# A change to a kernel

A Trainium2 kernel in raw Bass. Each change is traced through the code before it is run; then its result is given, and at the end why.

## The inputs

From the reference program:

~~~python
D_MODEL = 2048
BATCH = 1
SEQ = 256
DEPTH = 2
N_META = 16
GRID_W = 64
EPS = 1e-6
NA_HEADS = 8
NA_DIM = 128
NA_WIDTH = NA_HEADS * NA_DIM
WIN_H = 8
WIN_W = 16
NA_QB = 16
NA_KSPAN = NA_QB + WIN_W
ML_HEADS = 4
ML_QK = 128
ML_V = 256
ML_QK_WIDTH = ML_HEADS * ML_QK
ML_WIDTH = ML_HEADS * ML_V
ML_CHUNK = 64
MIX_WIDTH = NA_WIDTH + ML_WIDTH
EVEN_SIZES = (NA_WIDTH, NA_WIDTH, NA_WIDTH, ML_QK_WIDTH, ML_QK_WIDTH, ML_WIDTH, ML_WIDTH, 4 * ML_HEADS)
EVEN_IN = 3 * NA_WIDTH + 2 * ML_QK_WIDTH + 2 * ML_WIDTH + 4 * ML_HEADS
GLA_HEADS = 4
GLA_DK = 256
GLA_DV = 512
GLA_KW = GLA_HEADS * GLA_DK
GLA_VW = GLA_HEADS * GLA_DV
GLA_RANK = 16
GLA_TAU = 16.0
GLA_CHUNK = 64
ODD_SIZES = (GLA_KW, GLA_KW, GLA_VW, GLA_VW, GLA_RANK, GLA_RANK)
ODD_IN = 2 * GLA_KW + 2 * GLA_VW + 2 * GLA_RANK
D_FF = 5632
CONV_W = 3
N_EVEN = (DEPTH + 1) // 2
N_ODD = DEPTH // 2
kernel_name = 'hybrid_natten_mlstm_gla_encoder'
_drawn_inputs = setup_inputs
def setup_inputs(seed: int = 0) -> dict:
    key = jax.random.key(seed)
    ks = jax.random.split(key, 24)
    nrm = lambda kk, shape, scale: jax.random.normal(kk, shape, jnp.float32) * scale
    gain = lambda kk, shape: 1.0 + nrm(kk, shape, 0.02)
    f_bias = jnp.linspace(3.0, 6.0, ML_HEADS, dtype=jnp.float32)
    zeros_h = jnp.zeros((ML_HEADS,), jnp.float32)
    gate_offset = jnp.concatenate([zeros_h, f_bias, zeros_h, f_bias])
    return {
        'x': nrm(ks[0], (BATCH, SEQ, D_MODEL), 1.0),
        'meta_tokens': nrm(ks[1], (N_META, D_MODEL), 1.0),
        'norm_mix': gain(ks[2], (DEPTH, D_MODEL)),
        'norm_ffn': gain(ks[3], (DEPTH, D_MODEL)),
        'ab_w_in': nrm(ks[4], (N_EVEN, D_MODEL, EVEN_IN), D_MODEL ** -0.5),
        'ab_gate_bias': nrm(ks[5], (N_EVEN, 4 * ML_HEADS), 0.01) + gate_offset,
        'ab_q_gain': gain(ks[6], (N_EVEN, NA_DIM)),
        'ab_k_gain': gain(ks[7], (N_EVEN, NA_DIM)),
        'ab_rel_bias': nrm(ks[8], (N_EVEN, NA_HEADS, 2 * WIN_H - 1, 2 * WIN_W - 1), 0.02),
        'ab_ml_gain': gain(ks[9], (N_EVEN, ML_WIDTH)),
        'ab_w_out': nrm(ks[10], (N_EVEN, MIX_WIDTH, D_MODEL), MIX_WIDTH ** -0.5),
        'c_w_in': nrm(ks[11], (N_ODD, D_MODEL, ODD_IN), D_MODEL ** -0.5),
        'c_gate_up': nrm(ks[12], (N_ODD, 2, GLA_RANK, GLA_KW), GLA_RANK ** -0.5),
        'c_gate_bias': nrm(ks[13], (N_ODD, 2, GLA_KW), 0.1),
        'c_head_gain': gain(ks[14], (N_ODD, GLA_VW)),
        'c_w_out': nrm(ks[15], (N_ODD, GLA_VW, D_MODEL), GLA_VW ** -0.5),
        'ffn_w_up': nrm(ks[16], (DEPTH, D_MODEL, 2 * D_FF), D_MODEL ** -0.5),
        'ffn_conv_w': nrm(ks[17], (DEPTH, CONV_W, 2 * D_FF), CONV_W ** -0.5),
        'ffn_conv_b': nrm(ks[18], (DEPTH, 2 * D_FF), 0.01),
        'ffn_w_down': nrm(ks[19], (DEPTH, D_FF, D_MODEL), D_FF ** -0.5),
    }
def setup_inputs(seed=0):
    import zlib
    import numpy as np
    out = dict(_drawn_inputs(seed))
    spreads = {}
    factors = {'ab_q_gain': 8.0,
     'ab_k_gain': 8.0,
     'ab_rel_bias': 49.058,
     'ab_ml_gain': 5.2,
     'c_gate_bias': 2.868,
     'c_head_gain': 19.691,
     'ffn_conv_b': 5.145,
     'norm_ffn': 4.345}
    for name, (base, spread) in spreads.items():
        noise = np.random.default_rng([zlib.crc32(name.encode()), seed]).standard_normal(out[name].shape)
        drawn = base * np.exp(spread * noise) if base else spread * noise
        out[name] = __import__('jax').numpy.asarray(drawn.astype(out[name].dtype))
    for name, factor in factors.items():
        out[name] = (out[name] * factor).astype(out[name].dtype)
    return out
~~~

## The kernel

This version passes the check below. Parts that the changes do not touch are left out, as marked.

~~~python
import numpy as np
import concourse.bass as bass
from concourse import mybir
from contextlib import ExitStack
F32 = mybir.dt.float32
F32R = mybir.dt.float32r
BF16 = mybir.dt.bfloat16
U16 = mybir.dt.uint16
ALU = mybir.AluOpType
ACT = mybir.ActivationFunctionType
AX = mybir.AxisListType
P = 128
D = 2048
KT = D // P
SEQ, META = 256, 16
# ... lines 16 to 19 left out
GRID_W, WIN_W, WIN_H, ROWS = 64, 16, 8, SEQ // 64
# ... lines 21 to 55 left out
def build(nc, x, meta_tokens, norm_mix, norm_ffn, ab_w_in, ab_gate_bias, ab_q_gain, ab_k_gain,
# ... lines 57 to 93 left out
    for g, before in zip(gemms[1:], gemms):
# ... lines 95 to 99 left out
    with ctx:
# ... lines 101 to 109 left out
        act_hi = sb("act_hi", [P, KT, 2, T // 2], F32R)
        act_lo = sb("act_lo", [P, KT, 2, T // 2], F32R)
        raw = sb("raw", [P, 4, 4 * 256])
        w_hi = sb("w_hi", [P, 4, 4 * 256], F32R)
        w_lo = sb("w_lo", [P, 4, 4 * 256], F32R)
        ident = sb("ident", [P, P])
# ... lines 116 to 128 left out
        TB = T * 4
# ... lines 130 to 133 left out
        M = zone + 48 * TB + 3 * D * 4
# ... lines 135 to 189 left out
        kc = sb("kc", [P, 2, 2, T], at=M + 14 * TB)
# ... lines 191 to 199 left out
        tok_m = sb("tok_m", [P, 2, P], at=zone + 16 * TB)
        meta_g = sb("meta_g", [P, KT, META], at=zone + 24 * TB)
# ... lines 202 to 204 left out
        stage = sb("stage", [P, 9, P], at=M)
        ostage = sb("ostage", [P, 2, D], at=zone + 48 * TB)
        ostage_b = sb("ostage_b", [P, 256], at=zone + 48 * TB + 2 * D * 4)
        ps = ctx.enter_context(nc.psum_tensor("ps", [P, 8, 512], F32))
        pm = [ps[:, 4 + b, :] for b in range(4)]
        names = {}
        def S(name):
            if name not in names:
# ... lines 213 to 219 stand in the diff
            na_scores na_biased na_max na_exp na_norm na_ptdone na_ptcopied na_pv na_stored mask_done tail_added
            last_used last_added out_last sel_copied row_high row_split gup_high gup_split tail_rhigh tail_rsplit v_low ml_ptlow na_ptlow gl_ah gl_al
            nm_scores nm_max nm_exp nm_norm nm_ptdone nm_ptcopied
            pads ml_forget ml_input ml_c ml_cbk ml_ln ml_nm ml_en ml_cols ml_colc ml_cb ml_scores ml_x_done ml_w_done ml_pn ml_used
            ml_ptdone ml_ptcopied ml_pv ml_stored ml_normed ml_made po_sq po_sum po_ss po_rt po_gate
            gu_mm gu_x gu_neg gu_ln gu_min b_done gl_kc gl_km gl_up gl_g gl_cp gl_pv gl_stored
            lmask_done qv_mask_done out_done out_evac out_sent sel_done""".split()
        for n in all_sems:
            S(n)
        def bcast(ap, n, at=1):
            dims = [list(v) for v in ap.ap]
            dims.insert(at, [0, n])
            return bass.AP(ap.tensor, ap.offset, dims)
        def parted(ap):
            dims = [list(v) for v in ap.ap]
            step, n = dims.pop()
            return bass.AP(ap.tensor, ap.offset, dims + [[step, 2], [2 * step, n // 2]])
        def strided(ap, dims):
            return bass.AP(ap.tensor, ap.offset, [list(ap.ap[0])] + dims)
# ... lines 239 to 254 left out
        def total_of(ap, l, right):
# ... lines 256 to 262 left out
            return bass.AP(v.tensor, v.offset, dims)
# ... lines 264 to 268 left out
        def merged(hd, i):
            return kc[:, merges.index((hd, i)) % 2, :, :] if (hd, i) in merges else left_of(hd, "k")
        def woven(hd, j, t0, n, H):
# ... lines 272 to 274 left out
            return bass.AP(proj_all, x0, dims if H == 1 else dims + [[1, H]])
# ... lines 276 to 290 left out
        def before(t, table):
            return sum((len(v) if isinstance(v, tuple) else 1) for q, v in table.items() if q < t)
        NORM_V = [V_MIX, V_FFN, V_MIX + KT, V_FFN + KT]
        NORM_READY = [0, 32, 48, 80]
        NORM_EARLY = [0, 8, 12, 8]
# ... lines 296 to 304 stand in the diff
        ROW_LO = 32
        EVEN_VT = {17: ((0, 0), (1, 1)), 18: ((2, 0), (3, 1)), 28: ((4, 1),), 29: ((5, 1),), 30: ((6, 1),), 31: ((7, 1),),
                   78: ((8, 0), (9, 1)), 87: ((10, 3),), 88: ((11, 3),), 89: ((12, 3),), 95: ((13, 3),), 97: ((14, 3),), 99: ((15, 3),)}
        CB0 = 10
# ... lines 309 to 327 left out
        def closing(g, i, grp):
            return g["name"] == "down12" and isinstance(i, int) and i == g["iters"] - 1 and grp == 1
# ... lines 330 to 336 left out
        def _(sp):
            def fetch(g, i, s, wait=True):
                n = g["w"].shape[1]
                grp, c = s // g["gs"], s % g["gs"]
                kc = g["ks"][c]
                if wait:
                    sp.wait_ge(S("split_done"), (i + g["it0"]) * 8 + (s - 3))
                row = (g["row0"] + sum(g["ks"][:c])) * P
                if g["evac"] == "conv":
                    off, step = g["col0"] + grp * D_FF, 256
                else:
                    off, step = g["col0"] + grp * 256, g["ng"] * 256
                src = bass.AP(g["w"].tensor, g["w"].offset + row * n + off + i * step,
# ... lines 350 to 367 stand in the diff
            for v, n in ((norm_ffn, 32), (ab_ml_gain, 8), (c_head_gain, 16), (ab_q_gain, 1), (ab_k_gain, 1), (c_gate_bias, 16)):
                sp.dma_start(stage[at:at + n, 8, :], bass.AP(v.tensor, v.offset, [[P, n], [1, P]])).then_inc(S("param_in"), 16)
                at += n
            for s in range(4, 8):
                fetch(gemms[0], 0, s)
                if s >= 6:
                    for m in range(4 * (s - 6), 4 * (s - 5)):
                        layer, tap = m // 4, m % 4
                        v = ffn_conv_w[layer, tap] if tap < 3 else ffn_conv_b[layer]
                        sp.dma_start(stage[0:2 * FT, m, :], v.rearrange("(m p) -> m p", p=P)).then_inc(S("conv_in"), 16)
            for g in gemms:
                with sp.Fori(1 if g["it0"] == 0 else 0, g["iters"]) as i:
                    for s in range(8):
                        fetch(g, i, s)
            for n, (b, c0, cn) in enumerate(OUT_PARTS[:9]):
                sp.wait_ge(S("out_evac"), n + 1)
                sp.dma_start(out[0, b * P:(b + 1) * P, c0:c0 + cn], ostage[:, b, c0:c0 + cn]).then_inc(S("out_sent"), 16)
            sp.wait_ge(S("out_sent"), 16 * 10)
        @block.gpsimd
        def _(pool):
            chain = Chain(pool, S("pool_chain"))
            g_ = nc.gpsimd
            chain.link(g_.memset(ident[:, :], 0.0))
            g_.affine_select(out=ident[:, :], in_=ident[:, :], compare_op=ALU.not_equal, fill=1.0, base=0,
                             pattern=[[-1, P]], channel_multiplier=1).then_inc(S("const_done"), 1)
            pool.wait_ge(S("act_ready"), KT)
# ... lines 394 to 401 left out
            pool.wait_ge(S("par_evac"), 2)
# ... lines 403 to 411 left out
            def v_low(n, v):
                pool.wait_ge(S("vt_copied"), n + 1)
                c = VT_COL[n]
                g_.tensor_tensor(v_r[32:32 + META, c:c + P], v[:, n % 2, :], v_r[0:META, c:c + P].bitcast(F32),
                                 ALU.subtract).then_inc(S("v_low"), 1)
                pool.wait_ge(S("v_low"), n + 1)
            for t in range(QK_FIRST):
# ... lines 419 to 421 left out
                if hd is not None:
                    pool.wait_ge(S("ml_ptcopied"), 3 * hd + 3)
                    g_.tensor_tensor(ml_ptr[64:64 + META, :], ml_raw[:, :], ml_ptr[0:META, :].bitcast(F32),
                                     ALU.subtract).then_inc(S("ml_ptlow"), 1)
# ... lines 426 to 453 left out
            for t in range(META0, EVEN_TICKS):
# ... lines 455 to 458 left out
                if t in WEIGH_AT:
# ... lines 460 to 463 left out
                    g_.tensor_tensor(pt_r[64:64 + META, hd % 2, :], pt_raw[:, hd % 2, :], pt_r[0:META, hd % 2, :].bitcast(F32),
                                     ALU.subtract).then_inc(S("na_ptlow"), 1)
# ... lines 466 to 486 left out
            g_.tensor_scalar(qv_mask[:, 2:4], ident[0:META, META - 2:META], 2.0, None, ALU.mult)
            g_.tensor_copy(qv_mask[:, 4:5], ident[0:META, META - 1:META])
            g_.tensor_copy(qv_mask[:, 5:6], ident[0:META, META - 2:META - 1]).then_inc(S("qv_mask_done"), 1)
            for t in range(GL_TICKS):
                for n in GL_VT.get(t - 1, ()):
                    v_low(16 + n, vm)
                if t in AT_SPLIT:
                    hd = AT_SPLIT[t]
                    pool.wait_ge(S("gl_ah"), hd + 1)
                    g_.tensor_tensor(at_r[64:64 + META, Q0:T], at_m[0:META, hd % 2, Q0:T], at_r[0:META, Q0:T].bitcast(F32),
                                     ALU.subtract).then_inc(S("gl_al"), 1)
# ... lines 498 to 502 left out
                a, b = bc[:, 0, 2 * hd:2 * hd + 2, Q0:T], bc[:, 1, 2 * hd:2 * hd + 2, Q0:T]
                chain.link(g_.tensor_tensor(a, a, b, ALU.add))
                g_.tensor_tensor(a[:, 0, :], a[:, 0, :], a[:, 1, :], ALU.add).then_inc(S("po_sum"), 1)
        @block.scalar
# ... lines 507 to 513 stand in the diff
                              [[w.shape[1], P], [w.shape[1] * P, KT], [1, n]])).then_inc(S(arrived), 16)
            def load_more(q):
                if q == 0:
                    act.dma_start(gate_b[:, :], ab_gate_bias.rearrange("a g -> g a")).then_inc(S("tail_in"), 16)
                    load_tail(ab_w_in[0], AB_COLS, GATES, 0, "tail_in")
                elif q == 4:
                    load_tail(c_w_in[0], C_COLS, LRS, GATES, "c_tail_in")
            def hi(g, it, s):
                n = it + g["it0"]
                kc = g["ks"][s % g["gs"]]
                act.wait_ge(landed[s % 4], n * 32 + 16 * (s // 4 + 1))
                act.wait_ge(S("used"), n * 8 + (s - 3))
                A(w_hi[:, s % 4, 0:kc * 256], raw[:, s % 4, 0:kc * 256], ACT.Copy).then_inc(S("hi_done"), 1)
            def evac(g, i, grp, part=None):
# ... lines 528 to 531 left out
                if part != 2:
                    if grp == 0 and not (isinstance(c, int) and c == 0):
                        act.wait_ge(S("mid_done"), c * 2)
                    act.wait_ge(S("u_ready"), c * 2 + (grp + 1))
                    for m in range(2):
                        mt = i * 2 + (grp * FT + g["f0"] + m)
                        ins = A(acc[:, grp, m, o0:T], un[:, grp, m, o0:T], ACT.Identity,
                                bias=conv[:, g["layer"], 3, bass.ds(mt, 1)], scale=conv[:, g["layer"], 1, bass.ds(mt, 1)])
                    ins.then_inc(S("conv_mid"), 1)
                if grp == 1 and part != 1:
                    act.wait_ge(S("gates_done"), c + 1)
                    A(sg[:, :, o0:T], acc[:, 0, :, o0:T], ACT.Silu).then_inc(S("silu_done"), 1)
# ... lines 544 to 575 left out
            def norm_high(n, k):
                v0 = NORM_V[n]
                if n:
                    act.wait_ge(S("bank_free"), 2 + G[NORM_BEFORE[n]]["gr0"] + k // 2 + 1)
                A(act_hi[:, k, :, :], parted(h[:, k, :]), ACT.Copy, scale=vec[:, v0 + k:v0 + k + 1]).then_inc(S("x_hi"), 1)
            def square(q):
                A(sq[:, 4 * q:4 * q + 4, :], h[:, 4 * q:4 * q + 4, :], ACT.Square).then_inc(S("sq_ready"), 1)
            def square_tokens(b):
# ... lines 584 to 586 left out
                A(squared[:, b, :], tok[:, b, :], ACT.Square, accum_out=ssq[:, b:b + 1]).then_inc(S("ssq_ready"), 1)
# ... lines 588 to 596 left out
            def norm(n):
                g = G[NORM_BEFORE[n]]
                act.wait_ge(S("used"), 8 * (g["it0"] + g["iters"]))
                for k in range(NORM_EARLY[n], KT):
                    norm_high(n, k)
            def norm_side(n):
                for q in range(2 if n in SOON else 0, 4):
                    if n == 2 and q == 2:
                        act.wait_ge(S("gup_in"), 1)
                        for j in range(2):
                            act.dma_start(gup[RANK * j:RANK * (j + 1), j, :], c_gate_up[0, j]).then_inc(S("gup_in"), 16)
# ... lines 608 to 618 left out
                if n in (0, 2):
                    o, w = (0, GATES) if n == 0 else (GATES, LRS)
                    if n == 0:
                        act.wait_ge(S("tail_in"), 32)
                    else:
                        act.wait_ge(S("c_tail_in"), 16)
# ... lines 625 to 627 left out
                if n == 2:
                    act.wait_ge(S("gup_in"), 33)
# ... lines 630 to 649 left out
                if n == 0:
                    yield
                    act.wait_ge(S("par_done"), 2)
# ... lines 653 to 655 left out
                    A(vec[:, V_FFN:V_N], pm[3][:, 264 + V_FFN:264 + V_N], ACT.Copy).then_inc(S("par_evac"), 1)
# ... lines 657 to 668 left out
            def load_bias(n):
# ... lines 670 to 672 left out
                for rr in range(2):
                    r = 2 * qt + 1 - rr
                    dst = bias[64 * rr:64 * rr + 64, n % 4, META:T].rearrange("p (r c) -> p r c", r=ROWS)
                    off = ab_rel_bias.offset + hd * 15 * 31 + (WIN_H - 1 - r) * 31 + (WIN_W - 1) - (GRID_W - 1)
                    act.dma_start(dst, bass.AP(ab_rel_bias.tensor, off, [[1, GRID_W], [31, ROWS], [1, GRID_W]])).then_inc(S(f"bias_in{n % 4}"), 16)
            def even():
                M_ = ML_HEADS
                for t in range(EVEN_TICKS):
                    for n, b in EVEN_VT.get(t - 1, ()):
                        vt_copy(n, b)
                    if t == 1:
                        act.wait_ge(S("tail_evac"), 1)
                        act.wait_ge(S("pads"), 2)
                        for j in (1, 3, 0, 2):
                            dst = row_f[:, j // 2, :] if j % 2 else row_c[0:M_, j // 2, :]
                            act.dma_start(dst, tail[4 * j:4 * j + 4, :]).then_inc(S("ml_forget" if j % 2 else "ml_input"), 16)
# ... lines 689 to 729 left out
                    if hd is not None:
                        act.wait_ge(S("ml_pv"), hd + 1)
                        A(y_ml[:, 2 * hd:2 * hd + 2, :], ps[:, 4:6, 0:T], ACT.Copy).then_inc(S("ml_stored"), 1)
# ... lines 733 to 742 left out
                    if t in SIGMOID:
                        hd = SIGMOID[t]
                        act.wait_ge(S("bank_free"), 2 + G["na_in"]["gr0"])
# ... lines 746 to 758 left out
                    if t in QK_AT:
# ... lines 760 to 764 left out
                        act.wait_ge(S("bank_free"), 2 + G["na_in"]["gr0"] + 4 + k // 2 + 1)
# ... lines 766 to 788 left out
                    if t - 4 in NA_AT:
# ... lines 790 to 797 left out
                        for dst in (pt_r[0:META, hd % 2, :], pt_r[32:32 + META, hd % 2, :], pt_raw[:, hd % 2, :]):
                            if qt == 0:
                                A(dst[:, 0:META], na_mt[:, hd, :], ACT.Copy)
                            A(dst[:, t0:t0 + P], pm[2][0:META, 2 * P:3 * P][:, ::-1], ACT.Copy)
                        A(pt[:, hd % 2, :, t0:t0 + P], strided(pm[2][:, P - 1:P], [[P, 2], [-1, P]]),
                          ACT.Copy).then_inc(S("na_ptcopied"), 1)
                    if t - 1 in WEIGH_AT:
                        hd = WEIGH_AT[t - 1]
                        act.wait_ge(S("na_pv"), hd + 1)
                        if hd >= 4:
                            act.wait_ge(S("act_ready"), 24 + hd - 3)
                        A(ntmp[:, hd % 4, :], pm[3][:, 0:T], ACT.Copy).then_inc(S("na_stored"), 1)
                    if t in NA_HIGH:
                        hd = NA_HIGH[t]
                        if hd < 4:
                            act.wait_ge(S("used"), 8 * (G["ml_out"]["it0"] - 1) + 7)
                        act.wait_ge(S("na_stored"), hd + 1)
                        A(act_hi[:, 8 + hd, :, :], parted(ntmp[:, hd % 4, :]), ACT.Copy).then_inc(S("x_hi"), 1)
# ... lines 816 to 824 left out
                    for k in Y_SPLIT.get(t, ()):
                        act.wait_ge(S("used"), 8 * (G["ml_out"]["it0"] - 1) + 5 + k // 4)
                        act.wait_ge(S("ml_made"), k + 1)
                        A(act_hi[:, k, :, :], parted(y_ml[:, k, :]), ACT.Copy).then_inc(S("x_hi"), 1)
                    yield
            act.wait_ge(S("ones_done"), 1)
            act.wait_ge(S("const_done"), 2)
            A(rstd[:, 0:1], ones[:, 0:1], ACT.Copy)
            act.wait_ge(S("par_done"), 1)
            A(vec[:, 0:V_FFN], ps[:, 2, 0:V_FFN], ACT.Copy).then_inc(S("par_evac"), 1)
            act.wait_ge(S("par_evac"), 1)
            def first_high(p):
                act.wait_ge(S("xT_done"), 2 * p + 2)
# ... lines 838 to 849 stand in the diff
            def fill_odd(p):
# ... lines 851 to 865 stand in the diff
            hi(gemms[0], 0, 4)
            fill_odd(7)
            act.wait_ge(S("meta_in"), 16)
            A(squared_m[:, :], tok_m[:, :, :].rearrange("p j d -> p (j d)"), ACT.Square, accum_out=ssq[:, 2:3]).then_inc(S("ssq_ready"), 1)
# ... lines 870 to 904 left out
            def gla():
                act.wait_ge(S("bank_free"), 2 + G["v_in"]["gr0"])
                for t in range(GL_TICKS):
# ... lines 908 to 922 left out
                    if t in SILU:
                        hd = SILU[t]
                        act.wait_ge(S("bank_free"), 2 + G["v_in"]["gr0"] + 8 + 2 * (hd + 1))
# ... lines 926 to 956 left out
            def high(k):
                act.wait_ge(S("n_ready"), k + 1)
                act.wait_ge(S("used"), 8 * (G["gl_out0"]["it0"] - 1) + 5 + k // 4)
                A(act_hi[:, k, :, Q0 // 2:], parted(o_tile(k)[:, Q0:T]), ACT.Copy).then_inc(S("x_hi"), 1)
# ... lines 961 to 992 left out
        def _(dve):
# ... lines 994 to 996 left out
            V.memset(ones[:, :], 1.0).then_inc(S("ones_done"), 1)
# ... lines 998 to 1000 left out
            V.memset(eps[:, 1:2], EPS / GLA_SCALE ** 2).then_inc(S("const_done"), 1)
            dve.sem_inc(S("bank_free"), 2)
            V.memset(tail_st[:, :, GATES:LRS].bitcast(F32), 0.0)
            def lo(g, it, s):
                kc = g["ks"][s % g["gs"]]
                dve.wait_ge(S("hi_done"), (it + g["it0"]) * 8 + (s + 1))
                V.tensor_tensor(w_lo[:, s % 4, 0:kc * 256], raw[:, s % 4, 0:kc * 256],
                                w_hi[:, s % 4, 0:kc * 256].bitcast(F32), ALU.subtract).then_inc(S("split_done"), 1)
            def evac(g, i, grp, part=None):
# ... lines 1010 to 1013 left out
                if closing(g, i, grp):
                    for m in range(2):
                        if m:
                            dve.wait_ge(S("used"), n * 8 + 8)
                        else:
                            dve.wait_ge(S("last_used"), 1)
                        V.tensor_tensor(h[:, 14 + m, t0:T], ps[:, 2 * pair + m, 0:T - t0], h[:, 14 + m, t0:T], ALU.add).then_inc(S("last_added"), 1)
# ... lines 1021 to 1023 left out
                dve.wait_ge(S("used"), n * 8 + g["gs"] * (grp + 1))
                if g["evac"] == "resid":
# ... lines 1026 to 1029 left out
                    V.tensor_tensor(hh, banks, hh, ALU.add).then_inc(S("bank_free"), 1)
                    return
                rs = bcast(rstd[:, t0:T], 2)
                if g["evac"] == "v":
# ... lines 1034 to 1036 left out
                    V.tensor_tensor(ntmp[:, 2 * (gi % 2):2 * (gi % 2) + 2, :], banks, rs, ALU.mult).then_inc(S("bank_free"), 1)
                    return
                if g["evac"] == "store":
                    o = proj[:, bass.ds(i * 4 + (g["p0"] + 2 * grp), 2), t0:T]
                    V.tensor_tensor(o, banks, rs, ALU.mult).then_inc(S("bank_free"), 1)
# ... lines 1042 to 1045 left out
                if part != 2:
                    V.tensor_tensor(un[:, grp, :, t0:T], banks, rs, ALU.mult).then_inc(S("u_ready"), 1)
                    dve.wait_ge(S("u_ready"), c * 2 + (grp + 1))
                    dve.sem_inc(S("bank_free"), 1)
                if part == 1:
                    return
                dve.wait_ge(S("conv_mid"), c * 2 + (grp + 1))
# ... lines 1053 to 1063 left out
                if grp == 0:
                    ins.then_inc(S("gates_done"), 1)
                    dve.wait_ge(S("gates_done"), c + 1)
                    return
                link(ins)
                dve.wait_ge(S("silu_done"), c + 1)
                for m in range(2):
                    V.tensor_tensor(gp[:, m, o0:T], sg[:, m, o0:T], acc[:, 1, m, o0:T], ALU.mult).then_inc(S("mid_done"), 1)
                high = []
                for m in range(2):
                    dve.wait_ge(S("mid_done"), c * 2 + (m + 1))
# ... lines 1075 to 1152 left out
                V.tensor_scalar(r[:, 0:META], r[:, 0:META], ssq[:, 2:3], None, ALU.mult).then_inc(S("ssq_spread"), 1)
# ... lines 1154 to 1260 left out
            def even():
                one = bass.AP(ones, 0, [[P, ML_HEADS], [0, T]])
                for t in range(EVEN_TICKS):
                    if t == 4:
# ... lines 1265 to 1270 left out
                        V.tensor_tensor(row_c[0:ML_HEADS, :, :], row_c[0:ML_HEADS, :, :], row_b[:, :, :], ALU.subtract).then_inc(S("ml_c"), 1)
# ... lines 1272 to 1277 left out
                    if t == 7:
                        dve.wait_ge(S("row_high"), 1)
                        V.tensor_tensor(row_r[ROW_LO:ROW_LO + ML_HEADS, :, :], row_c[0:ML_HEADS, :, :],
                                        row_r[0:ML_HEADS, :, :].bitcast(F32), ALU.subtract).then_inc(S("row_split"), 1)
# ... lines 1282 to 1318 left out
                    for k in Y_SPLIT.get(t, ()):
                        dve.wait_ge(S("x_hi"), KT + k + 1)
                        V.tensor_tensor(act_lo[:, k, :, :], parted(y_ml[:, k, :]), act_hi[:, k, :, :].bitcast(F32),
                                        ALU.subtract).then_inc(S("act_ready"), 1)
# ... lines 1323 to 1325 left out
            def decays():
                for p in range(GLA_HEADS):
# ... lines 1328 to 1343 left out
                    V.scalar_tensor_tensor(b2, b2, 0.0, ge[:, :, :, :], ALU.min, ALU.subtract).then_inc(S("gu_min"), 1)
                    yield
                    yield
            def gates_side():
                dve.wait_ge(S("act_ready"), NORM_READY[2] + KT)
                V.memset(proj[:, 0:8, 0:Q0], 0.0)
                V.memset(gup[:, :, :], 0.0).then_inc(S("gup_in"), 1)
# ... lines 1351 to 1468 left out
            def low_gla(k):
                dve.wait_ge(S("x_hi"), 64 + k + 1)
                V.tensor_tensor(act_lo[:, k, :, Q0 // 2:], parted(o_tile(k)[:, Q0:T]), act_hi[:, k, :, Q0 // 2:].bitcast(F32),
                                ALU.subtract).then_inc(S("act_ready"), 1)
            def first_low(p):
                for k in (2 * p, 2 * p + 1):
# ... lines 1475 to 1509 stand in the diff
            lo(gemms[0], 0, 4)
            mixers = even()
            gemm(G["ml_in"], first=norm_side(0), beside=mixers)
            gemm(G["na_in"], beside=mixers)
# ... lines 1514 to 1539 left out
        def _(pe):
            mm = nc.tensor.matmul
            tr = nc.tensor.transpose
            def gemm(g, first=None, beside=None, last_beside=None):
                mid = g.get("mid")
                xh, xl = (g_hi, g_lo) if mid else (act_hi, act_lo)
# ... lines 1546 to 1548 left out
                def body(i, side=None):
                    n = i + g["it0"]
                    for s in range(8):
                        grp, c = s // g["gs"], s % g["gs"]
                        kc, k0 = g["ks"][c], sum(g["ks"][:c])
                        if c == 0:
                            pe.wait_ge(S("bank_free"), i * g["ng"] + (g["gr0"] + grp + 1))
                        opening = isinstance(n, int) and n == 0 and s < 4
                        if grp == 0 and not opening:
                            if mid:
# ... lines 1559 to 1578 stand in the diff
                            w0 = k * 256 + m * P
                            wh, wl = w_hi[:, s % 4, w0:w0 + P], w_lo[:, s % 4, w0:w0 + P]
                            end = c == g["gs"] - 1 and k == kc - 1
                            if g.get("wide") and not closing(g, i, grp):
                                mm(o2, wh, g_both[:, kk, :, :, t0 // 2:].rearrange("p c a b -> p c b a"), start=(c == 0 and k == 0), stop=False)
# ... lines 1584 to 1589 left out
                            if opening and j % 4 == 3:
                                for p in TURN_AFTER.get(2 * s + j // 4, ()):
                                    turn_in(p)
                        ins.then_inc(S("used"), 1)
# ... lines 1594 to 1604 left out
                else:
                    with pe.Fori(start, last) as i:
                        body(i)
                body(last, beside or last_beside)
            def turn_in(p):
                pe.wait_ge(S(f"tok_in{p}"), 16)
                if p == 2:
                    pe.wait_ge(S("par_evac"), 1)
                if p >= 3:
                    pe.wait_ge(S("act_ready"), 2 * (p - 3) + 2)
                    pe.wait_ge(S("h_act" if (p - 3) % 2 else "h_dve"), (p - 3) // 2 + 1)
                for k in (2 * p, 2 * p + 1):
                    for b in range(2):
                        ins = tr(ps[:, PAIR_BANK[p] + k % 2, b * P:(b + 1) * P], tok[:, b, k * P:(k + 1) * P], ident[:, :])
                    ins.then_inc(S("xT_done"), 1)
            def warm(n):
                for t in range(n):
                    mm(ps[:, 0, 0:P], ones[:, :], ones[:, :], start=True, stop=True)
# ... lines 1623 to 1629 stand in the diff
                    yield
                if n == 0:
                    pe.wait_ge(S("h_dve"), 4)
                    pe.wait_ge(S("h_act"), 4)
                    pe.wait_ge(S("ssq_spread"), 1)
# ... lines 1635 to 1638 left out
                if n in (0, 2):
                    w = GATES if n == 0 else LRS
                    pe.wait_ge(S("tail_split"), n // 2 + 1)
                    for k in range(KT):
                        xh, xl = (x_[:, k, :, :].rearrange("p a b -> p b a") for x_ in (act_hi, act_lo))
# ... lines 1644 to 1650 left out
                if n == 0:
                    pe.wait_ge(S("conv_in"), 16 * 8)
                    for j in range(8):
                        b = pm[2] if j < 5 else pm[3]
                        ins = tr(b[:, 88 * (j % 5):88 * (j % 5 + 1)], stage[0:88, j, :], ident[0:88, 0:88])
                    pe.wait_ge(S("param_in"), 16 * 6)
                    ins = tr(pm[3][:, 264:264 + V_N], stage[0:V_N, 8, :], ident[0:V_N, 0:V_N])
                    ins.then_inc(S("par_done"), 1)
                    yield
            def vt(n, src, b):
                tr(pm[b][0:META, 2 * P:3 * P], src[:, 0:META], ident[:, :])
                tr(pm[b][:, 0:P], src[:, META:META + P], ident[:, :])
                tr(pm[b][:, P:2 * P], src[:, META + P:T], ident[:, :]).then_inc(S("vt_done"), 1)
# ... lines 1664 to 1669 left out
            def even():
                gr = G["na_in"]["gr0"]
                for t in range(EVEN_TICKS):
                    if t == 0:
                        pe.wait_ge(S("par_evac"), 2)
# ... lines 1675 to 1695 left out
                    if u is not None:
                        hd, (t0, tn) = u // 3, TILES[u % 3]
                        if u == 0:
                            pe.wait_ge(S("bank_free"), 2 + 4)
# ... lines 1700 to 1716 left out
                    if u is not None:
# ... lines 1718 to 1724 left out
                        tr(b[:, P:P + tn], ml_sum[0:tn, META + P:T], ident[0:tn, 0:tn]).then_inc(S("ml_ptdone"), 1)
# ... lines 1726 to 1742 left out
                    for n, b in EVEN_VT.get(t, ()):
                        if n < 8:
                            pe.wait_ge(S("bank_free"), 2 + 4 + n // 2 + 1)
                        else:
                            pe.wait_ge(S("bank_free"), 2 + gr + 8 + (n - 8) // 2 + 1)
# ... lines 1748 to 1780 left out
                    if t - 3 in NA_AT:
# ... lines 1782 to 1788 left out
                        tr(b[:, P:2 * P], na_p[:, n % 2, META + P:T], ident[:, :]).then_inc(S("na_ptdone"), 1)
# ... lines 1790 to 1823 left out
            def gla():
                pe.wait_ge(S("bank_free"), 2 + G["v_in"]["gr0"])
                pe.wait_ge(S("gu_x"), GLA_HEADS)
                for t in range(GL_TICKS):
# ... lines 1828 to 1833 left out
                    for n in GL_VT.get(t, ()):
                        pe.wait_ge(S("bank_free"), 2 + G["v_in"]["gr0"] + n // 2 + 1)
# ... lines 1836 to 1872 left out
                    gram(b[:, P:2 * P], META, P, META + P, P, lk, rq)
                    ins = gram(b[:, 2 * P:3 * P + META], META + P, P, 0, META + P, rk, lq)
                ins.then_inc(S("gl_g"), 1)
            pe.wait_ge(S("ones_done"), 1)
            warm(6)
# ... lines 1878 to 1886 stand in the diff
            gemm(G["na_in"], beside=mixers)
            gemm(G["ml_out"], beside=mixers)
            finish(mixers)
            gemm(G["na_out"])
# ... lines 1891 to 1909 left out
            def ending():
                for t in range(8 * 4):
                    if t == 29:
                        pe.wait_ge(S("bank_free"), 2 + G["down12"]["gr0"] + 7)
                        for b in range(2):
                            for j in range(2):
                                ins = tr(pm[2 + b][:, j * P:(j + 1) * P], h[:, 12 + j, TILES[1 + b][0]:TILES[1 + b][0] + P], ident[:, :])
                            ins.then_inc(S("out_done"), 1)
                    for b in range(2):
                        q = at_tick(t, 8 + 1 + 2 * b, 8, 3)
                        if q is not None:
                            n, t0 = 2 * q + b, TILES[1 + b][0]
                            pe.wait_ge(S("bank_free"), 2 + G["down12"]["gr0"] + 2 * (q + 1))
                            if n >= 4:
                                pe.wait_ge(S("out_evac"), n - 3)
                            for j in range(4):
                                ins = tr(pm[n % 4][:, j * P:(j + 1) * P], h[:, 4 * q + j, t0:t0 + P], ident[:, :])
# ... lines 1927 to 1956 left out
~~~

## The check

Each version is built for the chip and then run in the instruction-level simulator with its race detector on. The run must end, and the outputs must be finite and agree with the reference within bounds. A version can fail by a data race, a semaphore race, a deadlock, NaN or inf, wrong values, a read of memory that it has not written, or a refusal by the build. The simulator fills memory that was never written with NaN and refuses most reads of bytes that still belong to an earlier tile.

## Change 1, to the kernel above

~~~diff
--- before.py
+++ after.py
@@ -213,7 +213,7 @@
                 names[name] = ctx.enter_context(nc.semaphore(name))
             return names[name]
         landed = [S(f"weights_landed{j}") for j in range(4)]
-        all_sems = """const_done ones_done half_in hi_half split_half meta_done meta_hi meta_ready ssq_ready ssq_spread gain_in param_in conv_in tail_in c_tail_in meta_in gup_in hi_done split_done used bank_free u_ready conv_mid gates_done
+        all_sems = """const_done ones_done half_in0 half_in1 hi_half split_half meta_done meta_hi meta_ready ssq_ready ssq_spread gain_in param_in conv_in tail_in c_tail_in meta_in gup_in hi_done split_done used bank_free u_ready conv_mid gates_done
             silu_done mid_done mid_split act_chain dve_chain pool_chain xT_done h_dve h_act par_done par_evac
             sq_ready sq_added ss_ready rt_ready rs_ready x_hi act_ready n_ready tail_high tail_split tail_done tail_evac
             vt_done vt_copied qk_sq qk_ss qk_rt qk_ready rq_rt bias_ready
@@ -296,9 +296,9 @@
         SOON = (1, 3)
         LATE, SOON_LATE = {6: 0, 7: 1}, {5: 0, 7: 1}
         PAIR_BANK = [4 if p % 3 == 0 else 6 if p % 3 == 1 else 2 for p in range(KT // 2)]
-        FETCH_AFTER = {2: 1, 4: 2, 6: 3}
+        FETCH_AFTER = {4: 2, 6: 3}
         TURN_AFTER = {0: (2,), 1: (3, 4), 2: (5,), 3: (6,), 4: (7,)}
-        meta_ps = ps[:, 1, 0:2 * P].rearrange("p (j t k) -> p k j t", j=2, t=META)
+        meta_ps = ps[:, 3, 2 * P:4 * P].rearrange("p (j t k) -> p k j t", j=2, t=META)
         NORM_BEFORE = [None, "na_out", "down02", "gl_out1"]
         VT_COL = [1024 + P * n for n in range(8)] + [P * n for n in range(8)] + [P * n for n in range(16)]
         EVEN_TICKS = 104
@@ -350,18 +350,19 @@
                               [[n, P], [n * P, kc], [1, 256]])
                 dst = raw[:, s % 4, 0:kc * 256].rearrange("p (k c) -> p k c", k=kc)
                 sp.dma_start(dst, src).then_inc(landed[s % 4], 16)
-            def fetch_half(b):
+            def fetch_half(s, b):
                 g = gemms[0]
                 n = g["w"].shape[1]
-                src = bass.AP(g["w"].tensor, g["w"].offset + 2 * b * P * n + g["col0"], [[n, P], [n * P, 2], [1, 256]])
-                dst = raw[:, 0, 512 * b:512 * (b + 1)].rearrange("p (k c) -> p k c", k=2)
-                sp.dma_start(dst, src).then_inc(landed[0] if b else S("half_in"), 16)
+                src = bass.AP(g["w"].tensor, g["w"].offset + (4 * s + 2 * b) * P * n + g["col0"], [[n, P], [n * P, 2], [1, 256]])
+                dst = raw[:, s, 512 * b:512 * (b + 1)].rearrange("p (k c) -> p k c", k=2)
+                sp.dma_start(dst, src).then_inc(landed[s] if b else S(f"half_in{s}"), 16)
+            sp.dma_start(stage[0:32, 8, :], bass.AP(norm_mix.tensor, norm_mix.offset, [[P, 32], [1, P]])).then_inc(S("gain_in"), 16)
             for p in range(KT // 2):
                 c0, n = 2 * p * P, 2 * P
                 sp.dma_start(tok[:, :, c0:c0 + n],
                              bass.AP(x.tensor, x.offset + c0, [[D, P], [P * D, 2], [1, n]])).then_inc(S(f"tok_in{p}"), 16)
-                if p < 2:
-                    fetch_half(p)
+                if p < 4:
+                    fetch_half(p // 2, p % 2)
                 if p in FETCH_AFTER:
                     fetch(gemms[0], 0, FETCH_AFTER[p], wait=False)
             at = 32
@@ -507,7 +508,6 @@
         def _(act):
             chain = Chain(act, S("act_chain"))
             A = nc.scalar.activation
-            act.dma_start(stage[0:32, 8, :], bass.AP(norm_mix.tensor, norm_mix.offset, [[P, 32], [1, P]])).then_inc(S("gain_in"), 16)
             act.dma_start(tok_m[:, :, :], bass.AP(meta_tokens.tensor, meta_tokens.offset, [[2 * P, P], [1, 2 * P]])).then_inc(S("meta_in"), 16)
             def load_tail(w, c0, n, o, arrived):
                 act.dma_start(tail_w[:, :, o:o + n], bass.AP(w.tensor, w.offset + c0,
@@ -838,12 +838,9 @@
                 for k in (2 * p, 2 * p + 1):
                     A(act_hi[:, k, :, META // 2:], parted(ps[:, PAIR_BANK[p] + k % 2, 0:SEQ]), ACT.Copy,
                       scale=vec[:, V_MIX + k:V_MIX + k + 1]).then_inc(S("x_hi"), 1)
-            def first_half(b):
-                if b:
-                    act.wait_ge(landed[0], 16)
-                else:
-                    act.wait_ge(S("half_in"), 16)
-                A(w_hi[:, 0, 512 * b:512 * (b + 1)], raw[:, 0, 512 * b:512 * (b + 1)], ACT.Copy).then_inc(S("hi_done" if b else "hi_half"), 1)
+            def first_half(s, b):
+                act.wait_ge(landed[s] if b else S(f"half_in{s}"), 16)
+                A(w_hi[:, s, 512 * b:512 * (b + 1)], raw[:, s, 512 * b:512 * (b + 1)], ACT.Copy).then_inc(S("hi_done" if b else "hi_half"), 1)
             def first_weights(q):
                 act.wait_ge(landed[q], 16)
                 A(w_hi[:, q, :], raw[:, q, :], ACT.Copy).then_inc(S("hi_done"), 1)
@@ -851,15 +848,17 @@
                 act.wait_ge(S("act_ready"), 2 * p + 2)
                 b = PAIR_BANK[p]
                 A(h[:, 2 * p:2 * p + 2, META:T], ps[:, b:b + 2, 0:SEQ], ACT.Copy).then_inc(S("h_act"), 1)
+            act.wait_ge(S("meta_done"), 2)
+            A(act_hi[:, :, :, 0:META // 2], parted(meta_g[:, :, :]), ACT.Copy).then_inc(S("meta_hi"), 1)
+            first_half(0, 0)
             for p in range(KT // 2):
                 first_high(p)
-                if p == 0:
-                    first_half(0)
-                    act.wait_ge(S("meta_done"), 2)
-                    A(act_hi[:, :, :, 0:META // 2], parted(meta_g[:, :, :]), ACT.Copy).then_inc(S("meta_hi"), 1)
                 if p == 1:
-                    first_half(1)
-                if p in (1, 3, 5):
+                    first_half(0, 1)
+                    first_half(1, 0)
+                if p == 2:
+                    first_half(1, 1)
+                if p in (3, 5):
                     first_weights((p + 1) // 2)
                 if p % 2 == 0 and p:
                     fill_odd(p - 1)
@@ -1475,35 +1474,35 @@
                     dve.wait_ge(S("x_hi"), k + 1)
                     V.scalar_tensor_tensor(act_lo[:, k, :, META // 2:], parted(ps[:, PAIR_BANK[p] + k % 2, 0:SEQ]), vec[:, V_MIX + k:V_MIX + k + 1],
                                            act_hi[:, k, :, META // 2:].bitcast(F32), ALU.mult, ALU.subtract).then_inc(S("act_ready"), 1)
-            def first_half(b):
-                dve.wait_ge(S("hi_done" if b else "hi_half"), 1)
+            def first_half(s, b):
+                dve.wait_ge(S("hi_done" if b else "hi_half"), s + 1)
                 c = 512 * b
-                V.tensor_tensor(w_lo[:, 0, c:c + 512], raw[:, 0, c:c + 512], w_hi[:, 0, c:c + 512].bitcast(F32),
+                V.tensor_tensor(w_lo[:, s, c:c + 512], raw[:, s, c:c + 512], w_hi[:, s, c:c + 512].bitcast(F32),
                                 ALU.subtract).then_inc(S("split_done" if b else "split_half"), 1)
             def fill_even(p):
                 b = PAIR_BANK[p]
                 V.tensor_copy(h[:, 2 * p:2 * p + 2, META:T], ps[:, b:b + 2, 0:SEQ]).then_inc(S("h_dve"), 1)
             dve.wait_ge(S("par_evac"), 1)
-            first_low(0)
             dve.wait_ge(S("meta_done"), 1)
             gains = vec[:, V_MIX:V_MIX + KT]
             V.tensor_tensor(meta_g[:, :, :].rearrange("p (k j) t -> p k j t", j=2), meta_ps,
                             bcast(gains.rearrange("p (k j) -> p k j", j=2), META, 3), ALU.mult).then_inc(S("meta_done"), 1)
-            V.tensor_copy(h[:, :, 0:META].rearrange("p (k j) t -> p k j t", j=2), meta_ps)
-            first_half(0)
+            dve.wait_ge(S("meta_done"), 2)
+            dve.wait_ge(S("meta_hi"), 1)
+            V.tensor_tensor(act_lo[:, :, :, 0:META // 2], parted(meta_g[:, :, :]), act_hi[:, :, :, 0:META // 2].bitcast(F32),
+                            ALU.subtract).then_inc(S("meta_ready"), 1)
+            first_half(0, 0)
             for p in range(KT // 2):
-                if p:
-                    first_low(p)
+                first_low(p)
                 if p == 0:
-                    dve.wait_ge(S("meta_done"), 2)
-                    dve.wait_ge(S("meta_hi"), 1)
-                    V.tensor_tensor(act_lo[:, :, :, 0:META // 2], parted(meta_g[:, :, :]), act_hi[:, :, :, 0:META // 2].bitcast(F32),
-                                    ALU.subtract).then_inc(S("meta_ready"), 1)
+                    V.tensor_copy(h[:, :, 0:META].rearrange("p (k j) t -> p k j t", j=2), meta_ps)
                 if p == 1:
-                    first_half(1)
-                if p == 1:
+                    first_half(0, 1)
                     fill_even(0)
-                if p in (1, 3, 5):
+                    first_half(1, 0)
+                if p == 2:
+                    first_half(1, 1)
+                if p in (3, 5):
                     lo(gemms[0], 0, (p + 1) // 2)
                 if p % 2 == 0 and p:
                     fill_even(p)
@@ -1559,20 +1558,20 @@
                                 pe.wait_ge(S("mid_split"), g["c0"] + (k0 + kc + 1) // 2)
                             else:
                                 pe.wait_ge(S("act_ready"), g["ready"] + k0 + kc)
-                        halved = isinstance(n, int) and n == 0 and s == 0
+                        halved = opening and s < 2
                         if halved:
                             pe.wait_ge(S("meta_ready"), 1)
-                            pe.wait_ge(S("split_half"), 1)
+                            pe.wait_ge(S("split_half"), s + 1)
                         else:
                             pe.wait_ge(S("split_done"), n * 8 + (s + 1))
                         pairs = [(m, k) for m in range(2) for k in range(kc)]
                         if opening:
-                            pairs = [(m, k) for k0_ in (0, 2) for m in range(2) for k in (k0_, k0_ + 1)]
+                            pairs = [(m, k) for k in range(kc) for m in range(2)]
                         for j, (m, k) in enumerate(pairs):
-                            if opening and j % 4 == 0:
-                                pe.wait_ge(S("act_ready"), k0 + k + 2)
+                            if opening and m == 0:
+                                pe.wait_ge(S("act_ready"), k0 + k + 1)
                             if halved and j == 4:
-                                pe.wait_ge(S("split_done"), 1)
+                                pe.wait_ge(S("split_done"), s + 1)
                             o = ps[:, 2 * (grp % 2) + m, 0:T - t0]
                             o2 = ps[:, 2 * (grp % 2) + m, :].rearrange("p (a b) -> p a b", a=2)
                             kk = g["x0"] + k0 + k
@@ -1623,7 +1622,7 @@
             def turn_meta():
                 pe.wait_ge(S("meta_in"), 16)
                 for j in range(2):
-                    ins = tr(ps[:, 1, j * P:(j + 1) * P], tok_m[:, j, :], ident[:, :])
+                    ins = tr(ps[:, 3, (2 + j) * P:(3 + j) * P], tok_m[:, j, :], ident[:, :])
                 ins.then_inc(S("meta_done"), 1)
             def norm_side(n):
                 for t in range(4 if n in SOON else 5 if n else 6):
@@ -1878,9 +1877,9 @@
             pe.wait_ge(S("const_done"), 2)
             pe.wait_ge(S("gain_in"), 16)
             tr(ps[:, 2, 0:V_FFN], stage[0:V_FFN, 8, :], ident[0:V_FFN, 0:V_FFN]).then_inc(S("par_done"), 1)
+            turn_meta()
             turn_in(0)
             warm(2)
-            turn_meta()
             turn_in(1)
             mixers = even()
             gemm(G["ml_in"], first=norm_side(0), beside=mixers)
~~~

### Trace

1. Hunks in order.
- `all_sems`: `half_in` becomes `half_in0 half_in1`.
- `FETCH_AFTER` loses the entry 2:1. `meta_ps` moves from bank 1 columns 0:256 to bank 3 columns 256:512.
- SP: `fetch_half(s, b)` fills raw slots 0 and 1 in halves; the `norm_mix` load (`gain_in`) comes to SP from ACT.
- ACT: `first_half(s, b)`; `meta_hi` and `first_half(0, 0)` move ahead of the p loop.
- DVE: meta work first; the copy of `meta_ps` into `h` moves behind `first_low(0)`.
- PE: slots 0 and 1 halved, pairs k-major, act_ready waits per k, `turn_meta` into bank 3 and before `turn_in(0)`.

2. Weight halves. SP for p = 0..3 calls (0,0), (0,1), (1,0), (1,1). b=0 raises `half_in{s}`, b=1 raises `landed[s]` by 16. Slots 2 and 3 follow p=4 and p=6. Every slot's `landed` still gets one 16 in the first round, so `hi(gemms[0], 0, 4)`, which needs 32 on `landed[0]`, still counts correctly. Source row `(4*s + 2*b)*P` gives k = 4s+2b and the next one, into columns 512b. That matches `w0 = k * 256 + m * P`.

3. Counts on ACT and DVE. `hi_half` goes 1, 2 for s=0,1. `hi_done` goes 1 (0,1), 2 (1,1), 3 and 4 from `first_weights(2)` and `first_weights(3)`, since (3+1)//2=2 and (5+1)//2=3. DVE waits s+1 in the same order, and `lo(…, 2)` waits hi_done ≥ 3. `split_half` reaches 1, 2 and `split_done` 1, 2, 3, 4. Each level has one meaning, so no semaphore race is found.

4. PE opening. Pairs are now (0,0),(1,0),(0,1),(1,1),… in (m,k). j=0 waits act_ready ≥ k0+1, j=2 ≥ k0+2, and j=4 (k=2) waits split_done ≥ s+1. j=0..3 use only k 0,1, the half covered by `split_half` ≥ s+1. Each m has its own bank, and `start=(c == 0 and k == 0)` still falls on that bank's first matmul. The order change does not break accumulation.

5. Could the start lock up? PE makes `par_done`, then `meta_done`=1. ACT makes `par_evac`, DVE makes `meta_done`=2, ACT `meta_hi`, DVE `meta_ready`. ACT's `first_half(0,0)` needs only SP. `turn_in(0)` and `turn_in(1)` need only tokens. No circle there.

6. Could the middle lock up? Index 0 (s=0, j=3) gives `turn_in(2)`. Index 1 gives `turn_in(3)`, wanting h_dve ≥ 1, from DVE p=1, and `turn_in(4)`, wanting h_act ≥ 1, from ACT p=2, whose `first_high(2)` needs xT_done 6, already supplied by `turn_in(2)`. `turn_in(5)` wants h_dve ≥ 2 (DVE p=2, after hi_done 2). `turn_in(6)` wants h_act ≥ 2 (ACT p=4, xT_done 10 from `turn_in(4)`). `turn_in(7)` wants h_dve ≥ 3 (DVE p=4). All move forward, so no deadlock.

7. Gain load. Same rows of `stage`, same `gain_in` and PE wait; only the queue differs. `turn_meta` writes bank 3 while ACT evacuates bank 2: different banks, no conflict.

8. Bank 3 has a second tenant. `PAIR_BANK[2]` is 2, so `turn_in(2)` writes k=4 to bank 2 and k=5 to bank 3, columns 0:256. The meta transposes sit in bank 3 columns 256:512, so bytes do not overlap. Question: are DVE's two reads of `meta_ps` finished before `turn_in(2)`?
The first, the multiply, increments `meta_done` to 2 and feeds `meta_ready`, which PE awaits at s=0. Closed.

9. The second is `V.tensor_copy(h[:, :, 0:META]…, meta_ps)`, now at p == 0 after `first_low(0)`. PE's waits before `turn_in(2)` are: `meta_ready` 1 (before the copy), `split_half` 1 (from `first_half(0, 0)`, before the copy), act_ready 1 and 2 (from `first_low(0)`, before the copy), `tok_in2` (SP) and `par_evac` 1 (ACT). The act_ready ≥ 2p-4 and h waits in `turn_in` apply only for `p >= 3`. The next DVE-dependent waits, act_ready 3 and split_done 1 at j=4, come after `turn_in(2)`.

10. The removed order: previously the copy stood before `first_half(0)`, whose `split_half` increment gated the s=0 matmuls. That cover went with the move. Lines 1584-1589, inside the pair loop, are left out; the printed ones give no wait on the copy.

11. Timing. Once act_ready is 2, DVE starts a copy of 256 fp32 per partition out of PSUM, while PE issues the k=1 matmuls for two m, then two transposes into bank 2, then two into bank 3. Nothing holds the transposes back if the copy lags, whichever wins in a given run. The Trainium skill's PSUM page says a TensorE write and a VectorE read in one bank × quadrant at the same time collide even at disjoint columns, and that guarding must be by bank. Both accesses span all four quadrants.

12. Remaining places. `turn_in(5)`, also on bank 3, waits h_dve ≥ 2, whose increments follow the copy on DVE. The copy still precedes `fill_even(0)`, so later readers of `h` gated by h_dve keep the same cover. `meta_g` and the meta columns of `act_hi` are disjoint from the token columns. One semaphore is added; the count cannot be formed from the printed lines.

13. Weighing: counts, halves and progress hold. The fault found is an unordered pair, DVE's late read of bank 3 against PE's `turn_in(2)` write into bank 3. Byte ranges are disjoint, so it shows only as a bank conflict, which leaves some room for a pass. The forecast is a data race.

Verdict before the run: it fails with a data race (chance of passing: 32 in 100).

### Result

The version failed with a data race.

~~~text
PsumBankConflict: PSUM bank conflict (core 0): PE WRITE(ps) and the earlier DVE READ(ps) both use PSUM bank 3, partitions 0-31, and nothing orders them: the earlier instruction is DVE instruction #12 and engine PE is only synchronized with DVE instructions through #11.
Prior Instruction I-5831 : DVE TensorCopy out=[dt.float32@h_49_set:[[4352, 128], [272, 16], [1, 16]]] in=[dt.float32@ps_set+1792:[[4096, 128], [1, 8], [8, 32]]] 
Current Instruction I-10149 :  PE Matmult out=[dt.float32@ps_set+1536:[[4096, 128], [1, 128]]] in=[dt.float32@ident_55_set:[[128, 128], [1, 128]], dt.float32@tok_127_set+640:[[4096, 128], [1, 128]]] start_tensor_calc=True stop_tensor_calc=True is_transpose=True tile_size=(128, 128) tile_position=(0, 0) 
~~~

## Trying a fix

Steps 9 and 10 found this pair. DVE instruction #12 is the late `meta_ps` copy (`ps` offset 1792, bank 3); the PE write at 1536 is `turn_in(2)` with k=5. PE knows DVE only through #11, the second `act_ready` increment, so the copy must precede that.

~~~diff
--- before.py
+++ after.py
@@ -1493,8 +1493,7 @@
                             ALU.subtract).then_inc(S("meta_ready"), 1)
             first_half(0, 0)
+            V.tensor_copy(h[:, :, 0:META].rearrange("p (k j) t -> p k j t", j=2), meta_ps)
             for p in range(KT // 2):
                 first_low(p)
-                if p == 0:
-                    V.tensor_copy(h[:, :, 0:META].rearrange("p (k j) t -> p k j t", j=2), meta_ps)
                 if p == 1:
                     first_half(0, 1)
~~~

The copy now stands before `first_low(0)`, and PE waits for `act_ready` 1 and 2 before `turn_in(2)`, so both reads of `meta_ps` are ordered before the bank 3 write. No count changes, the copy waits on nothing new, and `h_dve` still follows it. The remaining risk is a second fault in the halved weights or k-major opening, which the early stop may have hidden; the recounted waits show none. Chance of passing: 90 in 100.

The patched version passed the check.

The pass confirms that the copy before `first_low(0)` is ordered ahead of `turn_in(2)`, and shows no hidden second fault; the patched version was not run on a chip. It cures the fault, but gives up the late copy: the opening matmuls, through `act_ready`, now also wait for it. "so the copy must precede that" is too strong: an increment on the late copy, awaited before `turn_in(2)`, would order the pair too.

## Why change 1 failed

The deciding rule, in the message and on the Trainium skill's PSUM page, keeps engines apart by bank × quadrant, disjoint columns included. Before the change `meta_ps` lay in bank 1, which the m=1 matmuls write, and `split_half` covered its late read. A run on the chip could come out wrong: overlap there raises `PSUM_COLLISION` and mostly gives the reader wrong data. The run does not show whether these two would overlap in time on a chip.

The trace in hindsight. The forecast was right, and by the reported cause. Step 9 decided it, with step 8 placing `turn_in(2)` in bank 3 and step 10 naming the lost cover.

Step 9's list, "PE's waits before `turn_in(2)` are", is incomplete: it omits `ones_done`, `const_done`, `bank_free`, `gain_in`, `meta_in`, `tok_in0` and `tok_in1`. Those met by DVE are raised before the copy, so the finding stands.

The result settles step 10's doubt about the left-out pair-loop lines: they hold no wait on the copy ahead of `turn_in(2)`. Step 12 left the semaphore total open; the patched version declares the same names as the failing one, and it was built and passed.

To carry over. When a temporary moves into a PSUM bank shared with another writer, or its read moves later on its engine, check every later access to that bank by another engine in a quadrant that the read touches, whatever its columns: it must stand behind a wait, direct or through other engines, that can be met only once the last read is done.
